# A change to a kernel

A Trainium2 kernel in Tile. Each change is traced through the code before it is run; then its result is given, and at the end why.

## The inputs

From the reference program:

~~~python
D_MODEL = 1024
BATCH = 1
SEQ = 256
DEPTH = 2
D_MIX = D_MODEL
RET_HEADS = 4
RET_HEAD_DIM = 128
RET_WIDTH = RET_HEADS * RET_HEAD_DIM
RET_CHUNK = 128
GDN_HEADS = 4
GDN_HEAD_DIM = 128
GDN_WIDTH = GDN_HEADS * GDN_HEAD_DIM
GDN_CHUNK = 64
CONV_K = 5
D_FF = 2816
MEM_LEN = 256
XATTN_HEADS = 4
XATTN_HEAD_DIM = D_MODEL // XATTN_HEADS
ROPE_BASE = 10000.0
NORM_EPS = 1e-6
N_SUBLAYERS = 4
IN_COLS = 4 * RET_WIDTH + 4 * GDN_WIDTH + 4 * GDN_HEADS
IN_SPLITS = (RET_WIDTH, 2 * RET_WIDTH, 3 * RET_WIDTH, 4 * RET_WIDTH,
             4 * RET_WIDTH + 3 * GDN_WIDTH, 4 * RET_WIDTH + 4 * GDN_WIDTH,
             4 * RET_WIDTH + 4 * GDN_WIDTH + 2 * GDN_HEADS)
DEPTH_2 = 1
CHUNK = 64
D_MIX_2 = D_MODEL
N_GROUPS = 4
GW = D_MIX_2 // N_GROUPS
HEAD_DIM = 64
N_HEADS_GROUP = GW // HEAD_DIM
ATTN_LEFT_CHUNKS = 8
N_BAND = ATTN_LEFT_CHUNKS + 1
REL_CLIP = 256
ATTN_SCALE = HEAD_DIM ** -0.5
NEG_INF = -1e30
RWKV_W_RANK = 32
RWKV_A_RANK = 32
RWKV_G_RANK = 64
LRU_CONV = 4
def setup_inputs(seed=0):
    out = dict(first_inputs(seed))
    for name, value in second_inputs(seed + 1).items():
        if name != "x":
            out[name + "_2"] = value
    return out
def setup_inputs(seed=0):
    import zlib
    import numpy as np
    out = dict(_drawn_inputs(seed))
    spreads = {}
    factors = {'gdn_norm': 3.545,
     'norm_mix_post_2': 2.952,
     'norm_mlp_pre_2': 2.791,
     'norm_mlp_post_2': 3.252,
     'attn_rel_bias_2': 5.705,
     'hgrn_norm_2': 5.191,
     'rwkv_w2_2': 4.658,
     'rwkv_a0_2': 5.795,
     'rwkv_ln_w_2': 5.56,
     'rwkv_ln_b_2': 25.096,
     'lru_conv_b_2': 28.24,
     'lru_wa_2': 139.944,
     'lru_ba_2': 200.0,
     'lru_bx_2': 200.0,
     'lru_wx_2': 34.208,
     'lru_lambda_2': 25.224,
     'lru_conv_w_2': 8.0}
    for name, (base, spread) in spreads.items():
        noise = np.random.default_rng([zlib.crc32(name.encode()), seed]).standard_normal(out[name].shape)
        drawn = base * np.exp(spread * noise) if base else spread * noise
        out[name] = __import__('jax').numpy.asarray(drawn.astype(out[name].dtype))
    for name, factor in factors.items():
        out[name] = (out[name] * factor).astype(out[name].dtype)
    return out
~~~

## The kernel

This version passes the check below. Parts that the changes do not touch are left out, as marked.

~~~python
import math
from contextlib import ExitStack
import numpy as np
import concourse.bass as bass
import concourse.tile as tile
from concourse import mybir
F32 = mybir.dt.float32
F32R = mybir.dt.float32r
U32 = mybir.dt.uint32
I32 = mybir.dt.int32
AF = mybir.ActivationFunctionType
ALU = mybir.AluOpType
AX = mybir.AxisListType
PSUM = bass.MemoryType.PSUM
EPS = 1e-6
DM = 1024
# ... lines 17 to 33 left out
GGRAM = 2.4
GTOK = 2.4
GDEC = 1.0
GAB = 1.0
GMAT = 1.2
# ... lines 39 to 44 stand in the diff
POOLN = 2
FB = ((0, 3), (1, 0), (1, 3))
W2COLS = [2048, 2176, 1792, 1920, 2304, 2432, 2560, 1024, 1152, 768, 896, 0, 128, 256, 384, 2688, 2816, 2944, 3072, 512, 640]
W2OUT = [0, 1, 6, 7, 2, 3, 4, 5]
def unit_plan():
    plan = {}
    def cols(key, arr, l, n0, nw):
        nk = 1024 // nw
        for u in range(8 // nk):
            plan[key + (u,)] = (arr, l, u * nk * 128, nk, n0, nw)
    def rows(key, arr, l, k0, n):
        for u in range(n):
            plan[key + (u,)] = (arr, l, k0 + u * 128, 1, 0, 1024)
    for l in range(2):
        for s in (1, 2):
            for j, (f0, fw) in enumerate(FBLK):
                cols((f"ffn{s}_gate", l, j), f"ffn{s}_gate", l, f0, fw)
                cols((f"ffn{s}_up", l, j), f"ffn{s}_up", l, f0, fw)
                rows((f"ffn{s}_down", l, j), f"ffn{s}_down", l, f0, fw // 128)
        for j in range(8):
            cols(("w_in", l, j), "w_in", l, j * 512, 512)
# ... lines 66 to 70 left out
    for j in range(5):
        for u in range(4):
            plan["mix2", j, u] = ("w_in_2", 0, u * 256, 2, W2COLS[j * 4:j * 4 + 4], 512)
    plan["mix2v", 0] = ("w_in_2", 0, 0, 8, W2COLS[20:21], 128)
    cols(("mix2t",), "w_in_2", 0, 1280, 512)
    for i, k in enumerate(W2OUT):
        plan["w_out2", i] = ("w_out_2", 0, k * 128, 1, 0, 1024)
# ... lines 78 to 80 left out
    return plan
# ... lines 82 to 88 left out
def pack(inputs):
    g = {k: np.asarray(v) for k, v in inputs.items()}
    a = {k: g[k] for k in ("norm_pre", "norm_post", "mem_norm", "gdn_norm")}
    a["x"], a["mem"] = g["x"][0], g["mem"][0]
    wst = np.empty((len(PLAN), 128, 1024), np.float32)
    for i, (nm, l, k0, nk, n0, nw) in enumerate(PLAN.values()):
        w = g[nm][l, k0:k0 + nk * 128]
# ... lines 96 to 98 left out
    a["wab"] = np.ascontiguousarray(g["w_in"][:, :, 4096:].reshape(2, 8, 128, 16).transpose(0, 2, 1, 3)).reshape(2, 128, 128)
# ... lines 100 to 108 left out
def pack2(g, a):
    n = lambda k: g[k + "_2"][0]
    cols = []
    def add(name, v, w=1):
        PV[name] = (sum(c.shape[1] for c in cols), w)
        v = v.reshape(-1, 128, w).transpose(1, 0, 2)
        cols.append(v.reshape(128, -1))
# ... lines 116 to 127 left out
    a["lora"] = z2[:, :768].copy()
# ... lines 129 to 145 left out
def constants():
# ... lines 147 to 155 left out
    for d in range(2):
        for b in LEVELS:
# ... lines 158 to 160 left out
            lv.append(((i[:, None] // (2 * b) == cm[None] // (2 * b)) & (rowhalf[:, None] == 1 - d)).astype(f))
    c["lvl"] = np.concatenate(lv, 1)
    p = []
    for d in range(2):
        r, cc = (m, t) if d == 0 else (t, m)
        p.append(((t // 2 == m // 2) & (cc < r)).astype(f) - np.eye(128, dtype=f))
# ... lines 167 to 178 left out
    for b in HLEV:
        hm.append((t // (2 * b) == m // (2 * b)) & ((t // b) % 2 == 0) & ((m // b) % 2 == 1))
# ... lines 181 to 184 left out
def interleave(k, main, fill, gain=1.0, gated=False):
    main = k.stream(main, "m")
    credit = 0.0
    for slack in main:
        if gated:
            k.after_main = k.last
        credit += slack * gain
        while credit > 0:
            c = next(fill, None)
            if c is None:
                credit = 0.0
                break
            credit -= c
    k.after_main = None
def rep(t, n):
    return t.rearrange("p (o c) -> p o c", o=1).to_broadcast([128, n, t.shape[1]])
def drain(gen):
    for _ in gen:
        pass
# ... lines 204 to 212 left out
def mixed(main, side, rate):
    t = 0.0
    for c in main:
        yield c
        t += c
        if t > rate:
            t = 0.0
            yield 0.5 * (next(side, None) or 0.0)
def chain(*gens):
    for g in gens:
        yield from g
class K:
    marks = None
    def __init__(self, ctx, tc, A, out):
        self.tc, self.nc, self.A, self.out = tc, tc.nc, A, out
        p = lambda n, b, **k: ctx.enter_context(tc.tile_pool(name=n, bufs=b, **k))
        self.cst = p("cst", 1)
# ... lines 230 to 233 left out
        self.hp = p("hp", HP)
        self.cp = p("cp", CP)
        self.sm = p("sm", 12)
        self.accp = p("acc", 4, space=PSUM)
# ... lines 238 to 249 stand in the diff
        nc.vector.memset(self.one, 1.0)
        self.lnsc = self.tab(1)
        nc.vector.memset(self.lnsc, math.log(128 ** -0.5))
# ... lines 253 to 258 stand in the diff
            if st == "m" and HIGH:
                with self.tc.high_priority(offset=HIGH):
                    c = next(gen, None)
            else:
                c = next(gen, None)
            self.st = old
# ... lines 265 to 270 left out
    def gate(self, ins):
        if self.anchor is not None:
            self.order_after(ins, self.anchor)
    def mark(self, label):
        if self.marks is not None:
            self.marks.append((int(self.nc.get_next_instruction_name()[2:]), label))
    def tab(self, w):
        self.used += w
        assert self.used <= self.tables.shape[1]
        return self.tables[:, self.used - w:self.used]
    def const(self, name, w):
        t = self.tab(w)
        self.gate(self.nc.sync.dma_start(t, self.A[name]))
        return t
# ... lines 285 to 290 stand in the diff
        return self.wp.tile([128, 512], dt, name=name, tag="w")
    def c(self, name, dt=F32):
        return self.cp.tile([128, 512], dt, name=name, tag="c")
# ... lines 294 to 299 stand in the diff
            return self.mbank()
        return self.accp.tile([128, 512], F32, name=name, tag="acc")
    def tbank(self):
        if self.st == "m":
            return self.bank()
        return self.trp.tile([128, 512], F32, name="tr", tag="tr")
    def mbank(self):
        return self.mmp.tile([128, 512], F32, name="mm", tag="mm")
    def bc(self, ap, w):
        return ap.rearrange("(o n) -> o n", o=1).to_broadcast([128, w])
    def bcast(self, ap, name):
        t = self.q(name)
        self.gate(self.nc.sync.dma_start(t, self.bc(ap, DM)))
        return t
    def split(self, raw, h, l, eng=None, scale=None):
        if scale is None:
            a = self.nc.scalar.copy(h, raw)
# ... lines 317 to 322 left out
    def plan(self, key, n):
        self.order += [key + (u,) for u in range(n)]
    def fetch(self):
        key = self.order.pop(0)
        raw = self.raw.tile([128, 1024], F32, name="raw")
        self.nc.sync.dma_start(raw, self.A["wst"][UIDX[key]])
# ... lines 329 to 332 left out
        for i, after in zip(self.split(raw, h, l, self.nc.gpsimd if pooled else None), self.behind or ()):
            if not pooled:
                self.order_after(i, after)
        self.queue.append((key, h, l))
    def units(self, key, n, u0=0):
        r = []
        while len(self.queue) < n + 4 and self.order:
            self.fetch()
        for u in range(n):
            k, h, l = self.queue.pop(0)
            assert k == key + (u0 + u,), (k, key)
            r.append((h, l))
        return r
# ... lines 346 to 353 left out
    def place(self, ins):
        if self.st == "m":
# ... lines 356 to 367 left out
    def newT(self, n=2):
        f = lambda nm: [self.q(nm, F32R).rearrange("p (a b) -> p a b", a=4) for _ in range(n)]
        return f("xh"), f("xl")
    def put(self, ps, T, c0, n, t, scale=None):
# ... lines 372 to 377 left out
    def toT(self, src, T, c0, n, t, scale=None):
        ps = self.tbank()
# ... lines 380 to 384 left out
    def normT(self, src, wb, T, t):
        nc = self.nc
        ss = self.small(2, "ss")
        for g in range(2):
            nc.scalar.activation(self.junk, src[:, g * 512:g * 512 + 512], AF.Square, accum_out=ss[:, g:g + 1])
        s1 = self.small(1, "s1")
        nc.gpsimd.tensor_tensor(out=s1, in0=ss[:, 0:1], in1=ss[:, 1:2], op=ALU.add)
        rs = self.rsqrt(s1, 1.0 / DM, EPS)
        for g in range(2):
            sl = slice(g * 512, g * 512 + 512)
            u = self.w("u")
            nc.vector.scalar_tensor_tensor(out=u, in0=src[:, sl], scalar=rs, in1=wb[:, sl], op0=ALU.mult, op1=ALU.mult)
            self.toT(u, T, g * 4, 4, t)
    def post(self, t, banks, wb, half):
        nc = self.nc
        ss = self.small(2, "ss2")
        for g in range(2):
            nc.scalar.activation(self.junk, banks[g], AF.Square, accum_out=ss[:, g:g + 1])
# ... lines 403 to 405 left out
        rs = self.rsqrt(s1, f / DM, f * EPS)
        for g in range(2):
            d = self.w("pd")
            sl = slice(g * 512, g * 512 + 512)
# ... lines 410 to 418 stand in the diff
            self.mm3(ps[:, :fw], *self.lhs(T, k, t), H[:, sl], L[:, sl], k == 0, k == 7)
            if k % 2 == 1 and k < 7:
                yield 1.3 * fw / 512
            if k == 3 and mid:
                mid()
        use(ps)
        yield 1.3 * fw / 512
    def proj(self, t, T, units, fw=512):
        r = []
        drain(self.proj_g(t, T, units, r.append, fw))
        return r[0]
    def projT_g(self, T, units, c, use, bank=None):
        ps = (bank or self.mbank)()
        for k in range(8):
            H, L = units[k // 2]
            sl = slice((k % 2) * 512 + c * 128, (k % 2) * 512 + (c + 1) * 128)
            self.mm3(ps[:, :256], H[:, sl], L[:, sl], T[0][k // 4][:, k % 4], T[1][k // 4][:, k % 4], k == 0, k == 7)
            if k == 3:
                yield 1.3
        use(ps[:, :256])
        yield 1.3
    def down_g(self, banks, t, T, units, k0, nk, first, last, gouter=False):
        def one(f, g):
            H, L = units[f]
# ... lines 443 to 455 left out
    def out_early(self, key, n, T, wpost, order=range(8)):
        wpost()
        self.obanks = [[self.tbank(), self.tbank()], [self.mbank(), self.mbank()]]
        us = self.units(key, n)
        for f in range(n):
            for t in range(2):
                for g in range(2):
                    H, L = us[f]
# ... lines 464 to 466 left out
    def out_late(self, key, n, T, wpost, after, order=range(8)):
        us = self.units(key, 8 - n, n)
        for t in range(2):
            drain(self.down_g(self.obanks[t], t, T, us, order[n:], 8 - n, False, True, True))
            self.post(t, self.obanks[t], wpost(), False)
            after(t)
    def linear_out_g(self, t, us, T, wpost, after, order=range(8)):
        wpost()
        banks = [self.bank(), self.bank()]
        yield from self.down_g(banks, t, T, us, order, 8, True, True, True)
        self.post(t, banks, wpost(), False)
        after(t)
    def ffn_plan(self, l, s):
        nm = f"ffn{s}"
        for j, (f0, fw) in enumerate(FBLK):
# ... lines 482 to 488 stand in the diff
        accs = [[self.bank() for g in range(2)] for t in range(2)]
        hp = [None]
        def act(t, pg, pu, fw):
            if t == 0:
                hp[0] = self.newT(1)
            s_ = self.w("sg")
            nc.scalar.activation(s_[:, :fw], pg[:, :fw], AF.Silu)
            h = self.w("hf")
            nc.vector.tensor_tensor(out=h[:, :fw], in0=pu[:, :fw], in1=s_[:, :fw], op=ALU.mult)
            self.toT(h, hp[0], 0, fw // 128, t)
            return hp[0]
        for j, (f0, fw) in enumerate(FBLK):
            n = fw // 128
            first, last = j == 0, j == len(FBLK) - 1
# ... lines 503 to 508 stand in the diff
            if first or last:
                g0 = self.proj(0, T, gu, fw)
                uu = self.units((nm + "_up", l, j), n)
                u0 = self.proj(0, T, uu, fw)
                hT = act(0, g0, u0, fw)
                g1 = self.proj(1, T, gu, fw)
                du = self.units((nm + "_down", l, j), n)
                if last:
                    dn(0, hT)
                u1 = self.proj(1, T, uu, fw)
                act(1, g1, u1, fw)
                if last:
                    self.post(0, accs[0], wpost(), True)
                    after(0)
# ... lines 523 to 525 left out
                if last:
                    self.post(1, accs[1], wpost(), True)
                    after(1)
            else:
                g0 = self.proj(0, T, gu, fw)
                g1 = self.proj(1, T, gu, fw)
                uu = self.units((nm + "_up", l, j), n)
                u0 = self.proj(0, T, uu, fw)
                hT = act(0, g0, u0, fw)
                u1 = self.proj(1, T, uu, fw)
                act(1, g1, u1, fw)
                du = self.units((nm + "_down", l, j), n)
                dn(0, hT)
                dn(1, hT)
    def rotary_tables(self):
        nc, A = self.nc, self.A
        pi = self.tab(2).bitcast(I32)
        nc.sync.dma_start(pi, A["positions"])
# ... lines 544 to 550 left out
        for t in range(2):
# ... lines 552 to 559 left out
            sn = self.tab(64)
            nc.scalar.activation(sn, ang, AF.Sin)
            cs = self.tab(64)
# ... lines 563 to 565 left out
            self.sin.append(sn)
            self.cos.append(cs)
    def flip(self, src, name):
        dst = self.q(name, F32R)
        for t in range(2):
            ps = self.bank("tp")
            self.transposes(ps, src[:, t * 512:t * 512 + 512].bitcast(F32), 4)
            self.nc.scalar.copy(dst[:, t * 512:t * 512 + 512], ps)
        return dst
    def tri_inverse(self, Mr, d, out):
        nc = self.nc
        v8 = lambda t: t.rearrange("p (h c) -> p h c", h=8)
        Y = self.q("Y", F32R)
# ... lines 579 to 581 left out
        for li, b in enumerate(LEVELS):
# ... lines 583 to 594 left out
            Y = self.flip(X, "Y")
# ... lines 596 to 602 left out
        P1s = self.cp.tile([128, 1024], F32R, name="P1s", tag="p1s", bufs=2)[:, :576]
        nc.scalar.copy(P1s[b, 64:], P1[b])
        if d:
            nc.scalar.copy(P1s[b, :64], P1[b, :64])
# ... lines 607 to 614 left out
        out.append(Y)
    def solve(self, Yv, Mv, op, R, Rr, w, n):
        nc = self.nc
        S = [slice(h * n, h * n + n) for h in range(4)]
        ps = self.bank("W")
        for h in range(4):
            self.mm(ps[:, S[h]], Yv(h), Rr[:, S[h]])
        nc.scalar.copy(w, ps[:, :4 * n])
        yield 1.2
        for it in range(REFINE):
# ... lines 625 to 628 left out
            nc.vector.tensor_tensor(out=r_, in0=R, in1=ps[:, :4 * n], op=op)
            yield 2.0
            ps = self.bank("dW")
            for h in range(4):
                self.mm(ps[:, S[h]], Yv(h), r_[:, S[h]])
# ... lines 634 to 644 stand in the diff
        tri = self.tri
# ... lines 646 to 653 stand in the diff
        nc.sync.dma_start(par[:, 8:16], self.bc(A["alog"][l], 8))
        nc.sync.dma_start(par[:, 16:24], self.bc(A["lgam"][l], 8))
        nw = self.small(1, "gdnw")
        nc.sync.dma_start(nw, A["gdn_norm"][l].rearrange("(p o) -> p o", o=1))
        nc.vector.tensor_scalar(out=nw, in0=nw, scalar1=0.5, scalar2=None, op0=ALU.mult)
        cw = self.small(60, "cw")
        nc.sync.dma_start(cw, A["conv"][l])
        nega = self.small(8, "nega")
        self.st = "m"
        zz = self.q("zz")
        self.st = "f"
        gs, betas, ngc, egcs, egts, negs = {}, {}, {}, {}, {}, {}
        E = [None, None]
        def z_use(t):
            return lambda ps: self.silu2(zz[:, t * 512:t * 512 + 512], ps)
        def ab():
            v2 = lambda x: x.rearrange("p (t c) -> p t c", t=2)
            pb = lambda x: x.rearrange("p (o c) -> p o c", o=1).to_broadcast([128, 2, 8])
            ps = self.bank("ab")
            for t in range(2):
                for k in range(8):
                    sl = slice(k * 16, k * 16 + 16)
                    self.mm3(ps[:, t * 16:t * 16 + 16], *self.lhs(T, k, t), wabh[:, sl], wabl[:, sl], k == 0, k == 7)
            yield 1.0
            z = self.small(32, "z16")
            p2 = v2(ps[:, :32])
            nc.vector.tensor_tensor(out=v2(z)[:, :, :8], in0=p2[:, :, :8], in1=pb(par[:, :8]), op=ALU.add)
            nc.vector.tensor_scalar(out=v2(z)[:, :, 8:], in0=p2[:, :, 8:], scalar1=-1.0, scalar2=None, op0=ALU.mult)
            e = self.small(32, "e16")
            nc.scalar.activation(e, z, AF.Abs)
            nc.scalar.activation(e, e, AF.Exp, scale=-1.0)
            e = self.log1p_small(e, 32)
            sp = self.small(32, "sp16")
            nc.vector.scalar_tensor_tensor(out=sp, in0=z, scalar=0.0, in1=e, op0=ALU.max, op1=ALU.add)
            g = self.small(16, "g8")
            nc.vector.tensor_tensor(out=v2(g), in0=v2(sp)[:, :, :8], in1=pb(nega), op=ALU.mult)
            b = self.small(16, "beta")
            nc.scalar.activation(v2(b), v2(sp)[:, :, 8:], AF.Exp, scale=-1.0)
            yield 4.0
            ps = self.bank("cum")
            for t in range(2):
                gs[t], betas[t] = g[:, t * 8:t * 8 + 8], b[:, t * 8:t * 8 + 8]
                for d in range(2):
                    c, o = gs[t][:, d * 4:d * 4 + 4], t * 16 + d * 4
                    self.mm(ps[:, o:o + 4], tri[:, d * 128:d * 128 + 128], c)
                    self.mm(ps[:, o + 8:o + 12], tri[:, 256 + d * 128:384 + d * 128], c)
            gc, ng = self.small(16, "ngc"), self.small(16, "negegc")
            nc.vector.tensor_scalar(out=v2(gc), in0=v2(ps[:, :32])[:, :, :8], scalar1=-1.0, scalar2=None, op0=ALU.mult)
            ee = self.small(32, "ee")
            nc.scalar.activation(ee, ps[:, :32], AF.Exp)
            nc.vector.tensor_scalar(out=v2(ng), in0=v2(ee)[:, :, :8], scalar1=-1.0, scalar2=None, op0=ALU.mult)
            for t in range(2):
                ngc[t], negs[t] = gc[:, t * 8:t * 8 + 8], ng[:, t * 8:t * 8 + 8]
                egcs[t], egts[t] = ee[:, t * 16:t * 16 + 8], ee[:, t * 16 + 8:t * 16 + 16]
            yield 1.0
        def decay():
            for d in range(2):
                E[d] = self.q("E")
                for t in range(2):
                    R = self.bank("R")
                    o = E[d][:, t * 512:t * 512 + 512]
                    self.mm(v4(R), self.identr, rep(self.madd[:, d * 128:d * 128 + 128], 4), True, False)
                    for h in H4:
                        c = d * 4 + h
                        self.mm(R[:, S4[h]], gs[t][:, c:c + 1].to_broadcast([128, 128]), tri[:, d * 128:d * 128 + 128], False, h == 3)
                    for h in H4:
                        c = d * 4 + h
                        nc.scalar.activation(o[:, S4[h]], R[:, S4[h]], AF.Exp, bias=ngc[t][:, c:c + 1])
# ... lines 722 to 732 stand in the diff
        def qkv(kinds):
            for kind, blk in kinds:
                us = self.units(("w_in", l, blk), 4)
                tl = self.q("conv")
# ... lines 737 to 739 left out
                for h in H4:
                    def use(ps, h=h):
                        c0 = ((blk - 4) * 4 + h) * 5
                        o = tl[:, h * 256:h * 256 + 256]
                        st = self.h("st")
                        nc.scalar.copy(st, ps)
                        nc.scalar.activation(o, st, AF.Copy, scale=cw[:, c0 + 2:c0 + 3])
                        for i in (0, 1, 3, 4):
# ... lines 748 to 750 left out
                            eng.scalar_tensor_tensor(out=o[:, lo:hi], in0=st[:, lo + d:hi + d], scalar=cw[:, c0 + i:c0 + i + 1],
                                                     in1=o[:, lo:hi], op0=ALU.mult, op1=ALU.add)
                    yield from self.projT_g(T, us, h, use)
# ... lines 754 to 764 left out
                                    self.mm(ssp[kind][:, c:c + 1], sq[:, hh * 256 + t * 128:hh * 256 + t * 128 + 128], self.one)
        nrm = {}
        def norms(kind):
            ssb = self.small(8, "ssb")
# ... lines 769 to 776 stand in the diff
            us = self.units(("w_in", l, 3), 4)
            rg.append(self.q("rg"))
            for t in range(2):
                yield from self.proj_g(t, T, us, lambda ps: self.silu2(rg[0][:, t * 512:t * 512 + 512], ps))
            us = self.units(("w_in", l, 2), 4)
            rv.append(self.q("rv"))
            for t in range(2):
                yield from self.proj_g(t, T, us, lambda ps: nc.scalar.copy(rv[0][:, t * 512:t * 512 + 512], ps))
        def ret_proj():
# ... lines 786 to 789 left out
            def mid():
                while late:
                    late.pop(0)()
            for kind, blk in (("q", 0), ("k", 1)):
                us = self.units(("w_in", l, blk), 4)
                RT[kind] = self.q("rT")
                for t in range(2):
                    def use(ps):
# ... lines 798 to 802 left out
                        def fin(r_=r_, dst=v4(RT[kind])[:, :, t * 128:t * 128 + 128]):
                            tp = self.tbank()
                            self.transposes(tp, r_, 4)
                            nc.scalar.copy(dst, v4(tp))
                        late.append(fin)
                    yield from self.proj_g(t, T, us, use, mid=mid)
            mid()
        mT = []
        def retention():
            self.mark("ret2")
            rel = self.q("rel")
            self.gate(nc.sync.dma_start(rel, A["rel"]))
            PT = []
            for h in H4:
# ... lines 817 to 819 left out
                nc.scalar.activation(d_, rel[:, :512], AF.Copy, scale=par[:, 16 + h:17 + h])
                nc.vector.scalar_tensor_tensor(out=d_, in0=rel[:, 512:], scalar=par[:, 20 + h:21 + h], in1=d_, op0=ALU.mult, op1=ALU.add)
                nc.scalar.activation(d_, d_, AF.Exp, bias=self.lnsc)
                ps = self.mbank()
# ... lines 824 to 827 left out
                PT.append(p_)
                yield 0.9
            mT.append(self.newT())
            for t in range(2):
                ps = self.mbank()
                st = self.small(24, "bst")
                mv = self.small(8, "mv")
                for h in H4:
                    for j in range(2):
                        self.mm(ps[:, S4[h]], PT[h][:, j * 256 + t * 128:j * 256 + t * 128 + 128], rv[0][:, j * 512 + h * 128:j * 512 + h * 128 + 128], j == 0, j == 1)
                    nc.vector.bn_stats(st[:, h * 6:h * 6 + 6], ps[:, S4[h]])
                    nc.vector.bn_aggr(mv[:, h * 2:h * 2 + 2], st[:, h * 6:h * 6 + 6])
                yield 1.7
                mv2 = mv.rearrange("p (h two) -> p h two", two=2)
                rs = self.rsqrt(mv2[:, :, 1], 4.0, 4 * EPS, 4)
                y = self.w("ry")
                for h in H4:
                    nc.vector.tensor_scalar(out=y[:, S4[h]], in0=ps[:, S4[h]], scalar1=mv[:, h * 2:h * 2 + 1], scalar2=rs[:, h:h + 1], op0=ALU.subtract, op1=ALU.mult)
# ... lines 846 to 860 stand in the diff
        Mn, Mr, At, Y, cc = {}, {}, {}, ([], []), []
        kt, vn = [None], [None]
        rnk = self.small(8, "rnk")
        def gram():
# ... lines 865 to 868 left out
            for t in range(2):
                nk = n_[:, t * 4:t * 4 + 4]
                nc.vector.reciprocal(rnk[:, t * 4:t * 4 + 4], nk)
                nc.vector.tensor_scalar(out=rnk[:, t * 4:t * 4 + 4], in0=rnk[:, t * 4:t * 4 + 4], scalar1=0.5, scalar2=None, op0=ALU.mult)
                n2 = self.small(4, "nk2")
                nc.vector.tensor_tensor(out=n2, in0=nk, in1=nk, op=ALU.mult)
                c = self.small(8, "cc")
                for d in range(2):
                    nc.vector.tensor_tensor(out=c[:, d * 4:d * 4 + 4], in0=betas[t][:, d * 4:d * 4 + 4], in1=n2, op=ALU.mult)
                cc.append(c)
            for t in range(2):
# ... lines 880 to 885 left out
                for d in range(2):
                    M = Mn[d][:, ts_]
                    for h in H4:
                        nc.vector.scalar_tensor_tensor(out=M[:, S4[h]], in0=G[:, S4[h]], scalar=cc[t][:, d * 4 + h:d * 4 + h + 1],
# ... lines 890 to 893 left out
        def qk():
            for t in range(2):
# ... lines 896 to 900 left out
                for d in range(2):
                    At[d] = E[d]
                    a_ = e_ = E[d][:, t * 512:t * 512 + 512]
                    for h in H4:
                        nc.vector.scalar_tensor_tensor(out=a_[:, S4[h]], in0=Q[:, S4[h]], scalar=cc[t][:, d * 4 + h:d * 4 + h + 1],
                                                       in1=e_[:, S4[h]], op0=ALU.mult, op1=ALU.mult)
                yield 1.0
        def tok():
            kt[0], vn[0] = self.q("kt"), self.q("vn")
            for t in range(2):
                kp = self.bank("kp")
                sc = self.small(4, "ksc")
                nc.vector.tensor_tensor(out=sc, in0=egts[t][:, t * 4:t * 4 + 4], in1=cc[t][:, t * 4:t * 4 + 4], op=ALU.mult)
# ... lines 914 to 919 left out
                for h in H4:
                    sl = slice(h * 256 + t * 128, h * 256 + t * 128 + 128)
                    self.tr(vp[:, S4[h]], F["v"][:, sl])
                    nc.scalar.activation(vn[0][:, S4[t * 4 + h]], vp[:, S4[h]], AF.Copy, scale=rnk[:, t * 4 + h:t * 4 + h + 1])
# ... lines 924 to 926 left out
        def apply(d, t, R, Rr):
# ... lines 928 to 930 left out
            yield from self.solve(lambda h: Y[d][0][:, sl(h)], lambda h: Mn[d][:, sl(h)], ALU.subtract, R, Rr, W[d][:, t * 512:t * 512 + 512], 128)
        def chunks(d):
# ... lines 933 to 935 left out
            nc.scalar.copy(vr, va)
            yield from apply(d, ta, va, vr)
# ... lines 938 to 941 left out
            nc.scalar.copy(S, ps)
# ... lines 943 to 950 left out
            nc.scalar.copy(rr_, rhs)
# ... lines 952 to 958 left out
            yield from apply(d, tb, rhs, rr_)
        def gdn_out(t):
# ... lines 961 to 969 left out
            for h in H4:
                nc.scalar.activation(self.junk[:, S4[h]], o[:, S4[h]], AF.Square, accum_out=ms[:, h:h + 1])
# ... lines 972 to 981 left out
            self.toT(y, mT[0], 4, 4, t, nw)
            yield 0.5
        interleave(self, gram(), fill, GGRAM)
        self.mark("levels")
        interleave(self, rr(self.tri_inverse(Mr[0], 0, Y[0]), self.tri_inverse(Mr[1], 1, Y[1])), fill, GAIN)
        while not late_ok:
            next(fill)
        self.mark("qk")
        interleave(self, chain(tok(), qk()), fill, GTOK)
        self.mark("chunks")
        interleave(self, rr(chunks(0), chunks(1)), fill, CGAIN, True)
        while not mT:
            next(fill)
        self.mark("gdn out")
        interleave(self, rr(gdn_out(0), gdn_out(1)), fill, CGAIN, True)
        self.mark("rest")
# ... lines 998 to 1035 stand in the diff
            for c in range(4):
                yield from self.projT_g(T, us, c, lambda ps: nc.scalar.activation(QT[j][:, c * 256:c * 256 + 256], ps, AF.Copy, scale=1.0 / 16))
            qdone.add(j)
        def att(t, j):
            while j not in qdone:
                yield 0.7
            sc = self.bank("sc")
            for hh in range(2):
                for c in range(2):
                    self.mm(sc[:, hh * 256:hh * 256 + 256], QT[j][:, (hh * 2 + c) * 256 + t * 128:(hh * 2 + c) * 256 + t * 128 + 128],
                            KT[j][:, (hh * 2 + c) * 256:(hh * 2 + c) * 256 + 256], c == 0, c == 1)
# ... lines 1047 to 1050 left out
            sm = self.small(2, "psum")
            for hh in range(2):
                sl = slice(hh * 256, hh * 256 + 256)
                nc.scalar.activation(p_[:, sl], sc[:, sl], AF.Exp, bias=mx[:, hh:hh + 1], accum_out=sm[:, hh:hh + 1])
            rc = self.small(2, "rc")
            nc.vector.reciprocal(rc, sm)
# ... lines 1057 to 1063 left out
            nc.scalar.copy(pt, tp)
# ... lines 1065 to 1068 left out
            for hh in range(2):
                for dc in range(2):
                    c = hh * 2 + dc
                    for m in range(2):
                        self.mm(op[:, c * 128:c * 128 + 128], V[m][:, j * 512 + c * 128:j * 512 + c * 128 + 128],
# ... lines 1074 to 1080 stand in the diff
        ou = self.units(("xattn_o", l), 8)
        for t in range(2):
            drain(self.linear_out_g(t, ou, oT, wpost, after))
    def mix2_plan(self):
        self.plan(("mix2t",), 4)
        for j in range(5):
            self.plan(("mix2", j), 4)
        self.plan(("mix2v",), 1)
        self.plan(("w_out2",), 8)
# ... lines 1090 to 1107 left out
    def mix2_consts(self):
        nc, A = self.nc, self.A
        self.pv = self.tab(A["pv"].shape[1])
        nc.sync.dma_start(self.pv, A["pv"])
        k = self.k2 = {}
        new = lambda name, w: k.setdefault(name, self.tab(w))
# ... lines 1114 to 1152 left out
    def mix2_tables(self):
# ... lines 1154 to 1159 left out
        nc.sync.dma_start(self.rst, self.A["rst"])
        nc.sync.dma_start(self.lrubd, self.A["lrubd"])
    def mix2(self, T, wpost, after):
        nc, A, k2 = self.nc, self.A, self.k2
# ... lines 1164 to 1168 left out
        V = nc.vector.tensor_tensor
# ... lines 1170 to 1173 left out
        mT = []
        self.st = "m"
# ... lines 1176 to 1185 left out
        self.st = "f"
        IG = self.q("IG")
        def ig_use(t):
            def f(ps):
                nc.scalar.copy(IG[:, t * 256:t * 256 + 256], ps[:, :256])
                self.silu2(IG[:, 512 + t * 256:768 + t * 256], ps[:, 256:512])
            return f
        us = self.units(("mix2t",), 4)
        for t in range(2):
            drain(self.proj_g(t, T, us, ig_use(t)))
# ... lines 1196 to 1198 left out
        def shift(dst, mi):
            def use(ps):
                st = self.h("st")
# ... lines 1202 to 1212 left out
        def block(j):
            if j < 5:
                us = self.units(("mix2", j), 4)
# ... lines 1216 to 1218 left out
            else:
                us = self.units(("mix2v",), 1)
# ... lines 1221 to 1230 left out
        drain(block(0))
# ... lines 1232 to 1408 left out
        def head_stats(src, eps, centred):
            if centred:
                st, mv = self.small(24, "bst"), self.small(8, "mv")
# ... lines 1412 to 1450 left out
        def attention():
# ... lines 1452 to 1457 left out
            for t, hs in ((0, (0, 2, 1, 3)), (1, (0, 2)), (1, (1, 3))):
# ... lines 1459 to 1473 left out
                sm = self.small(4, "asm")
# ... lines 1475 to 1498 left out
        def conv_use(f):
            def use(ps):
                st = self.h("st")
# ... lines 1502 to 1509 left out
        def gelu2(out):
            def use(ps):
# ... lines 1512 to 1553 left out
        def hgrn():
# ... lines 1555 to 1594 left out
            for lv, b in enumerate(HLEV):
# ... lines 1596 to 1600 left out
                if b == 64:
# ... lines 1602 to 1614 left out
                    for o in range(2):
# ... lines 1616 to 1619 left out
                        nc.scalar.copy(A8[:, o * 256:o * 256 + 256], ps[:, :256])
                else:
                    V(out=bl(x_)[:, :, 1], in0=bl(c_)[:, :, 1], in1=ref, op=ALU.subtract)
                ACT(x_, x_, AF.Exp)
                V(out=bl(x_)[:, :, 0], in0=bl(x_)[:, :, 0], in1=bl(k_)[:, :, 0], op=ALU.mult)
# ... lines 1625 to 1629 left out
            for t in range(2):
# ... lines 1631 to 1637 left out
                nc.scalar.copy(o[:, :256], ps[:, :256])
                _, rs = head_stats(o, 16 * EPS, False)
# ... lines 1640 to 1646 left out
                self.putc(ps, mT, 2, 2, t)
                yield 1.0
        def fill_all():
            yield from b1
            yield from block(2)
            hg = self.stream(hgrn(), "h")
            yield from mixed(chain(block(3), block(4), block(5)), hg, HRATE)
            self.mark("m2 side")
            mT.extend(self.newT())
            self.side = True
            yield from rr(self.stream(rr(attention(), lru()), SIDE), hg)
            yield from self.out_early(("w_out2",), 6, mT, wpost, W2OUT)
        fill = fill_all()
        interleave(self, rw_prep(), fill, GAIN2)
        self.mark("m2 mats")
        interleave(self, rw_mats(), fill, GMAT)
        self.mark("m2 levels")
        interleave(self, self.tri_inverse(P["Mr"], 0, YY), fill, GLEV2)
        self.mark("m2 chunks")
        interleave(self, rw_chunks(), fill, G2C, G2G)
        self.mark("m2 out")
        while not mT:
            next(fill)
        interleave(self, rr(rw_out(0), rw_out(1)), fill, G2C, G2G)
        self.mark("m2 rest")
        drain(fill)
        self.mark("w_out2")
        self.out_late(("w_out2",), 6, mT, wpost, after, W2OUT)
# ... lines 1675 to 1678 left out
    def mlp_plan(self):
        for j in range(8):
            self.plan(("mlp1", j), 4)
            self.plan(("mlp2", j), 4)
    def mlp(self, T, wpost, after):
# ... lines 1684 to 1686 left out
        for j in range(8):
            last = j == 7
            if last:
                wpost()
            us = self.units(("mlp1", j), 4)
            hT = self.newT(1)
# ... lines 1693 to 1698 left out
            for t in range(2):
                act(t, self.proj(t, T, us))
            us = self.units(("mlp2", j), 4)
            for t in range(2):
                drain(self.down_g(accs[t], t, hT, us, 0, 4, j == 0, last, last))
                if last:
                    self.post(t, accs[t], wpost(), False)
                    after(t)
    def mixer_tables(self):
        nc = self.nc
# ... lines 1709 to 1715 stand in the diff
        self.lvl = self.const("lvl", 640)
        self.pair = self.const("pair", 256)
        self.rotary_tables()
    def run(self, nsub=10):
        A, nc = self.A, self.nc
# ... lines 1721 to 1734 left out
        norm = lambda l, s, w: self.bcast(A[two[s, w]] if l == 2 else A["norm_" + w][l, s], "w" + w)
        for g in range(2):
            nc.sync.dma_start(self.x[0][:, g * 512:g * 512 + 512], A["x"][:128, g * 512:g * 512 + 512])
        self.anchor = None
        self.ident = self.const("ident", 128)
        wp = norm(*subs[0], "pre")
        self.fetch()
        nc.sync.dma_start(self.x[1], A["x"][128:])
        T = self.newT()
# ... lines 1744 to 1750 stand in the diff
            if (l, s) == (2, 0):
                self.mix2_tables()
            nT = []
            bw = {}
            def po(l=l, s=s, i=i, bw=bw):
# ... lines 1756 to 1760 left out
            if i + 1 < len(subs):
                def after(t, bw=bw, nT=nT, nl=subs[i + 1]):
                    if t == 0:
                        nT.extend(self.newT())
                    self.normT(self.x[t], bw["pre"], nT, t)
                    if t == (nl in FB):
                        self.behind = self.put_
            else:
                def after(t):
                    for g in range(2):
                        nc.sync.dma_start(self.out[t * 128:(t + 1) * 128, g * 512:g * 512 + 512], self.x[t][:, g * 512:g * 512 + 512])
# ... lines 1772 to 1780 stand in the diff
def kernel(**inputs):
    from concourse import bacc
    from concourse.bass_utils import run_bass_kernel_spmd
    arrays = {"in_" + k: np.ascontiguousarray(v) for k, v in pack(inputs).items()}
    nc = bacc.Bacc("TRN2", target_bir_lowering=False, num_devices=1)
    A = {k[3:]: nc.dram_tensor(k, v.shape, mybir.dt.from_np(v.dtype), kind="ExternalInput").ap() for k, v in arrays.items()}
    out = nc.dram_tensor("out", (256, DM), F32, kind="ExternalOutput").ap()
    with tile.TileContext(nc, auto_bufs=True, schedule_with_timeline_sim=True) as tc, ExitStack() as ctx:
        K(ctx, tc, A, out).run()
    r = run_bass_kernel_spmd(nc, [arrays], core_ids=[0])
    return np.asarray(r.results[0]["out"]).reshape(1, 256, DM)
~~~

## The check

Each version is built for the chip and then run in the instruction-level simulator with its race detector on. The run must end, and the outputs must be finite and agree with the reference within bounds. A version can fail by a data race, a semaphore race, a deadlock, NaN or inf, wrong values, a read of memory that it has not written, or a refusal by the build. The simulator fills memory that was never written with NaN and refuses most reads of bytes that still belong to an earlier tile. Tile gives a tile its slot at its first write; tiles of one tag take their slots in the order in which the code first writes them, while other ready work may be reordered; a deadlock over slots is found when the kernel is built. The race detector takes semaphore waits and drains, with what follows from them, as order. Queue order serves between TensorE's matmuls and transposes, except in the row-tile case below; on another engine it does not order a compute instruction's write after an earlier compute instruction's read, whatever the distance. It also counts as data races, when nothing orders them, two engines on one PSUM bank and 32-partition quadrant, reads included; two matmuls from different row tiles of one tiling mode into one bank and quadrant; and two Pool instructions in which different Q7 cores both read or both write the same 16 partitions, the cores being counted from each operand's start partition. A wait on an engine's compute instruction covers its earlier compute instructions. Most reads of SBUF or PSUM bytes last written under another tensor's name are refused, padding included.

## Change 1, to the kernel above

~~~diff
--- before.py
+++ after.py
@@ -39,6 +39,7 @@
 GLEV2 = 1.5
 HP = 2
 WP = 3
+LASTING = ('par', 'gdnw', 'cw', 'nega', 'g8', 'beta', 'ngc', 'negegc', 'ee', 'cc', 'rnk', 'nk2')
 CP = 6
 CPOOL = ""
 POOLED = ("w_in",)
@@ -238,12 +239,13 @@
         self.mmp = p("mmp", 2, space=PSUM)
         self.trp = p("trp", 2, space=PSUM)
         nc = self.nc
-        self.tables, self.used = self.cst.tile([128, 2200], F32, name="tables"), 0
+        self.tables, self.used = self.cst.tile([128, 7700], F32, name="tables"), 0
         self.x = []
         for t in range(2):
-            xt = self.cst.tile([128, DM], F32, name=f"x{t}")
-            self.x.append(xt)
-        self.junk = self.cst.tile([128, 512], mybir.dt.bfloat16, name="junk")
+            self.x.append(self.tab(DM))
+        self.junk = self.tab(256).bitcast(mybir.dt.bfloat16)
+        self.rtile = self.cst.tile([128, 1032], F32R, name="rtile")
+        self.keys = self.tab(2048)
         self.mhalf = self.tab(1)
         nc.vector.memset(self.mhalf, -0.5)
         self.one = self.tab(1)
@@ -253,6 +255,7 @@
         self.order, self.queue, self.nfetch, self.anchor, self.st = [], [], 0, None, "f"
         self.last = self.after_main = self.behind = None
         self.side = False
+        self.lasting = {}
     def stream(self, gen, st):
         while True:
             old, self.st = self.st, st
@@ -285,6 +288,19 @@
     def q(self, name, dt=F32):
         st = "m" if self.st == "m" else "f"
         return self.qp[st].tile([128, 1024], dt, name=name, tag="q" + st)
+    def own(self, name, dt, tag, bufs):
+        return self.cst.tile([128, 1024], dt, name=name, tag=tag, bufs=bufs)
+    def early_mem(self, l):
+        f = lambda nm: [self.own(nm, F32R, "memT", 4).rearrange("p (a b) -> p a b", a=4) for _ in range(2)]
+        mT = f("xh"), f("xl")
+        self.st = "m"
+        wb = self.bcast(self.A["mem_norm"][l], "wmem")
+        srcs = [self.q("mem") for _ in range(2)]
+        self.st = "f"
+        for t in range(2):
+            self.gate(self.nc.sync.dma_start(srcs[t], self.A["mem"][t * 128:(t + 1) * 128]))
+            self.normT(srcs[t], wb, mT, t)
+        return mT
     def w(self, name, dt=F32):
         if self.st in "sh":
             return self.wp.tile([128, 512], dt, name=name, tag="ws", bufs=WS)
@@ -294,6 +310,12 @@
     def h(self, name):
         return self.hp.tile([128, 256], F32, name=name, tag="h")
     def small(self, w, name="small"):
+        if name in LASTING:
+            if name not in self.lasting:
+                self.lasting[name] = [self.tab(2 * w), 0]
+            s = self.lasting[name]
+            s[1] ^= 1
+            return s[0][:, s[1] * w:s[1] * w + w]
         return self.sm.tile([128, w], F32, name=name, tag=f"s{w}{self.st}", bufs=8 if w <= 32 else 2)
     def bank(self, name="bank"):
         if self.st == "s":
@@ -410,9 +432,9 @@
             nc.vector.scalar_tensor_tensor(out=d, in0=banks[g], scalar=rs, in1=wb[:, sl], op0=ALU.mult, op1=ALU.mult)
             xg = self.x[t][:, sl]
             nc.vector.tensor_tensor(out=xg, in0=xg, in1=d, op=ALU.add)
-    def proj_g(self, t, T, units, use, fw=512, mid=None):
+    def proj_g(self, t, T, units, use, fw=512, mid=None, bank=None):
         nk = 1024 // fw
-        ps = self.mbank()
+        ps = (bank or self.mbank)()
         for k in range(8):
             H, L = units[k // nk]
             sl = slice((k % nk) * fw, (k % nk + 1) * fw)
@@ -482,7 +504,7 @@
             self.plan((nm + "_gate", l, j), fw // 128)
             self.plan((nm + "_up", l, j), fw // 128)
             self.plan((nm + "_down", l, j), fw // 128)
-    def ffn(self, l, s, T, wpost, after):
+    def ffn(self, l, s, T, wpost, after, side=None):
         nc = self.nc
         nm = f"ffn{s}"
         self.mark("ffn")
@@ -503,6 +525,8 @@
             gu = self.units((nm + "_gate", l, j), n)
             if j == TBJ and self.tri is None:
                 self.mixer_tables()
+            if j == 4 and side:
+                side()
             dn = lambda t, hT: drain(self.down_g(accs[t], t, hT, du, 0, n, first, last, last))
             if last:
                 wpost()
@@ -634,11 +658,14 @@
             nc.vector.tensor_tensor(out=w, in0=ps[:, :4 * n], in1=w, op=ALU.add)
             yield 1.2
     def mixer_plan(self, l):
-        for b in (7, 5, 3, 2, 4, 6, 0, 1):
+        for j in range(2):
+            self.plan(("xattn_k", l, j), 4)
+        for b in (5, 3, 2, 4, 6, 7, 0, 1):
             self.plan(("w_in", l, b), 4)
         self.plan(("w_out", l), 8)
-    def mixer(self, l, T, wpost, after):
+    def mixer(self, l, T, memT, wpost, after):
         nc, A = self.nc, self.A
+        KT = []
         H4 = range(4)
         S4 = [slice(h * 128, h * 128 + 128) for h in range(8)]
         v4 = lambda t, n=4: t.rearrange("p (h c) -> p h c", h=n)
@@ -646,8 +673,7 @@
         self.mark("ab")
         wab = self.small(128, "wab")
         nc.sync.dma_start(wab, A["wab"][l])
-        wabh = self.sm.tile([128, 128], F32R, name="wabh", bufs=1)
-        wabl = self.sm.tile([128, 128], F32R, name="wabl", bufs=1)
+        wabh, wabl = self.rtile[:, :128], self.rtile[:, 128:256]
         self.split(wab, wabh, wabl)
         par = self.small(24, "par")
         nc.sync.dma_start(par[:, 0:8], self.bc(A["dtb"][l], 8))
@@ -722,11 +748,8 @@
                     yield 2.0
         nc.scalar.activation(nega, par[:, 8:16], AF.Exp)
         nc.vector.tensor_scalar(out=nega, in0=nega, scalar1=-1.0, scalar2=None, op0=ALU.mult)
-        us = self.units(("w_in", l, 7), 4)
-        drain(self.proj_g(0, T, us, z_use(0)))
-        zg = self.proj_g(1, T, us, z_use(1))
-        interleave(self, ab(), zg, GAB)
-        drain(zg)
+        keys = self.mem_keys(l, *memT, KT)
+        interleave(self, ab(), keys, GAB)
         self.mark("qkv")
         F = {}
         ssp = {}
@@ -769,8 +792,9 @@
             nc.vector.tensor_copy(ssb, ssp[kind][:, :8])
             nrm[kind] = self.rsqrt(ssb, 1.0, 4 * EPS, 8)
         qg = qkv((("k", 5),))
-        interleave(self, decay(), qg, GDEC)
-        drain(qg)
+        early = chain(keys, qg)
+        interleave(self, decay(), early, GDEC)
+        drain(early)
         norms("k")
         RT, rv, rg = {}, [], []
         def ret_vg():
@@ -846,15 +870,18 @@
                 nc.gpsimd.tensor_tensor(out=y, in0=y, in1=rg[0][:, t * 512:t * 512 + 512], op=ALU.mult)
                 self.toT(y, mT[0], 0, 4, t)
                 yield 0.3
-        late_ok, memT = [], []
+        late_ok, again = [], []
         def fill_all():
             yield from ret_vg()
             yield from qkv((("q", 4), ("v", 6)))
             norms("q")
             late_ok.append(1)
+            us = self.units(("w_in", l, 7), 4)
+            for t in range(2):
+                yield from self.proj_g(t, T, us, z_use(t))
             yield from ret_proj()
             yield from retention()
-            memT.extend(self.mem_norm(l))
+            again.extend(self.mem_norm(l))
             yield from self.out_early(("w_out", l), 4, mT[0], wpost)
         self.mark("gram")
         fill = fill_all()
@@ -998,38 +1025,40 @@
         drain(fill)
         self.mark("w_out")
         self.out_late(("w_out", l), 4, mT[0], wpost, after)
-        return memT
-    def mem_norm(self, l):
+        return again, KT
+    def mem_norm(self, l, mT=None):
         nc, A = self.nc, self.A
         wb = self.bcast(A["mem_norm"][l], "wmem")
-        mT = self.newT()
+        mT = mT or self.newT()
         for t in range(2):
             src = self.q("mem")
             self.gate(nc.sync.dma_start(src, A["mem"][t * 128:(t + 1) * 128]))
             self.normT(src, wb, mT, t)
         return mT
     def xattn_plan(self, l):
-        for n in ("k", 0), ("k", 1), ("v", 0), ("q", 0), ("q", 1), ("v", 1):
+        for n in ("v", 0), ("q", 0), ("q", 1), ("v", 1):
             self.plan((f"xattn_{n[0]}", l, n[1]), 4)
         self.plan(("xattn_o", l), 8)
-    def xattn(self, l, T, mT, wpost, after):
+    def mem_keys(self, l, xh, xl, KT):
+        for j in range(2):
+            KT.append(self.keys[:, j * 1024:(j + 1) * 1024])
+            us = self.units(("xattn_k", l, j), 4)
+            for c in range(4):
+                yield from self.projT_g((xh, xl), us, c, lambda ps: self.nc.scalar.copy(KT[j][:, c * 256:c * 256 + 256], ps))
+    def xattn(self, l, T, mem, wpost, after):
         nc = self.nc
         self.mark("xattn")
+        mT, KT = mem
         self.st = "m"
-        KT = [self.q("KT") for _ in range(2)]
         V = [self.q("V") for _ in range(2)]
         QT = [self.q("QT") for _ in range(2)]
         self.st = "f"
         oT = self.newT()
         done, qdone = set(), set()
-        def kproj(j):
-            us = self.units(("xattn_k", l, j), 4)
-            for c in range(4):
-                yield from self.projT_g(mT, us, c, lambda ps: nc.scalar.copy(KT[j][:, c * 256:c * 256 + 256], ps), self.bank if j == 0 else None)
         def vproj(j):
             us = self.units(("xattn_v", l, j), 4)
             for t in range(2):
-                yield from self.proj_g(t, mT, us, lambda ps: nc.scalar.copy(V[t][:, j * 512:j * 512 + 512], ps))
+                yield from self.proj_g(t, mT, us, lambda ps: nc.scalar.copy(V[t][:, j * 512:j * 512 + 512], ps), bank=self.bank if j == 0 else None)
             done.add(j)
         def qproj(j):
             us = self.units(("xattn_q", l, j), 4)
@@ -1074,7 +1103,7 @@
                                 pt[:, (hh * 2 + m) * 128:(hh * 2 + m) * 128 + 128], m == 0, m == 1)
             self.put(op, oT, j * 4, 4, t)
             yield 0.5
-        fill = chain(kproj(0), kproj(1), vproj(0), qproj(0), qproj(1), vproj(1))
+        fill = chain(vproj(0), qproj(0), qproj(1), vproj(1))
         interleave(self, rr(*(att(t, j) for j in range(2) for t in range(2))), fill, XGAIN)
         drain(fill)
         self.mark("wo")
@@ -1709,7 +1738,7 @@
         self.tri = self.const("tri", 512)
         madd = self.w("madd0")
         nc.sync.dma_start(madd[:, :256], self.A["madd"])
-        rtab = self.cst.tile([128, 384], F32R, name="rtab")
+        rtab = self.rtile[:, 256:640]
         self.identr, self.madd = rtab[:, :128], rtab[:, 128:]
         nc.vector.tensor_copy(self.identr, self.ident)
         nc.vector.tensor_copy(self.madd, madd[:, :256])
@@ -1744,7 +1773,7 @@
         for t in range(2):
             self.normT(self.x[t], wp, T, t)
         self.tri = None
-        kv = None
+        kv, mem = None, []
         for i, (l, s) in enumerate(subs):
             if self.tri is None and s != 3 and (s or l == 2):
                 self.mixer_tables()
@@ -1772,9 +1801,9 @@
             if l == 2:
                 (self.mix2 if s == 0 else self.mlp)(T, po, after)
             elif s == 0 or s == 3:
-                self.ffn(l, 1 if s == 0 else 2, T, po, after)
+                self.ffn(l, 1 if s == 0 else 2, T, po, after, (lambda: mem.append(self.early_mem(l))) if s == 0 else None)
             elif s == 1:
-                kv = self.mixer(l, T, po, after)
+                kv = self.mixer(l, T, mem.pop(), po, after)
             else:
                 self.xattn(l, T, kv, po, after)
             T = nT
~~~

### Trace

**Step 1, the hunks in order.**
- `LASTING`: twelve names of small operands.
- `K.__init__`: `tables` goes from 2200 to 7700 columns. `x0`, `x1`, `junk` and `keys` become slices of it; `rtile` is new (F32R, 1032 columns).
- `self.lasting`: a dict of two-way slots.
- `own`, `early_mem`: tag `memT`, 4 slots; three `qm` tiles.
- `small`: a listed name alternates between two table slices.
- `proj_g`: a `bank` argument.
- `ffn`: `side` runs at `j == 4`.
- `mixer_plan`, `xattn_plan`: the `xattn_k` units move, and so does `w_in` block 7.
- `mixer`: `wabh`, `wabl` sit in `rtile`; keys replace the z projection beside `ab()`; z moves into `fill_all`.
- `mem_norm`, `mem_keys`, `xattn`: keys come from `self.keys`; `vproj(0)` takes `self.bank`.
- `mixer_tables`: `rtab` is `rtile[:, 256:640]`.
- `run`: the list `mem`, and the new arguments.

**Step 2, do the table columns suffice?** Two x slices take 2048, `junk` 256, `keys` 2048. Lasting widths are 24+1+60+8+16+16+16+16+32+8+8+4 = 209, doubled 418. Growth is 4770. The old tables passed an assert at 2200, so at most 6970 are used, under 7700. `used` only grows and each `tab` returns its own range, so no two of these overlap.

**Step 3, SBUF space.** `tables` adds 5500 × 4 = 22000 bytes and drops x (8192) and `junk` (1024). `rtile` is 4128 against 1536 + 1024. `memT` adds 16384. Net growth is 12784 + 1568 + 16384 = 30736 bytes per partition. The sizes of `qp`, `raw` and the split-unit pool are left out, so the total cannot be formed. This stays a risk.

**Step 4, two-way slots.** Can a live value be overwritten? `cc` is requested for t=0 (index 1) and t=1 (index 0); both stay live to `qk` and `tok`, and nothing asks again until layer 1. `nk2` has the same pattern and dies inside its loop. `ee`, `ngc`, `negegc`, `g8` and `beta` are asked once per mixer with both t inside, width 16 or 32. `par`, `cw`, `gdnw`, `nega` and `rnk` are asked once per mixer. In layer 1, the single names use the other half, while `cc` reuses halves after every layer 0 reader in code. The dependencies come from access history on the tile, so the later write waits. Each visible name keeps one width. Hidden callers cannot be judged.

**Step 5, unit order.** The plan gives `xattn_k` 0, 1, then blocks 5, 3, 2, 4, 6, 7, 0, 1, then `w_out`. Code takes `mem_keys` j=0 and j=1. `chain(keys, qg)` finishes keys before block 5. Then `ret_vg` takes 3 and 2, `qkv` takes 4 and 6, z takes 7, `ret_proj` takes 0 and 1. If `ab()` ends first, `drain(early)` completes keys. Xattn takes v0, q0, q1, v1 and then o, as planned. The assert in `units` holds.

**Step 6, `early_mem`.** D_FF is 2816 and a block is at most 512 wide, so `FBLK` has at least six entries and `j == 4` is reached. It runs once in each layer's first ffn, and `mem.pop()` takes one. Four `memT` tiles are requested: two xh, two xl. Their columns are written by `normT` for g=0,1 and t=0,1 before `mem_keys` reads all eight k and 256 rows. Layer 1 writes its `memT` tiles after layer 0's key matmuls, which are the last readers of layer 0's. Does `qm` run dry? Three tiles are asked (`wmem` and two `mem`), whereas the old xattn held six; at this point xattn's own have had their last read. The two source DMAs write whole tiles before `normT`. PSUM: the four accumulator banks are `accs`, while `toT` takes `tbank`, in the separate `trp` pool, so no wait on a live accumulator arises.

**Step 7, moved z.** `zz` is requested under `m` but gets its slot at first write, now after `E`, gram and part of the levels. Could the later claim block a slot cycle? Under the old order `zz` was already live at this point and stayed live to `gdn_out`; at each point in code the new live set is the old one or the old one minus `zz`. The claim therefore finds the slot the old code kept occupied. Written before read? `mT` fills only in `retention`, which follows both `proj_g(..., z_use(t))` calls in `fill_all`, and `while not mT: next(fill)` precedes `gdn_out`. Both 512-column halves are written. This closes.

**Step 8, keys.** `KT[j]` is `self.keys[:, j*1024:(j+1)*1024]`. Trip j=0, c=0 writes columns 0–255; j=1, c=3 writes 1792–2047. The lambda reads `j` and `c` when `use(ps[:, :256])` is called, before either moves on. `att` reads up to column (hh*2+c)*256+256 = 1024 of each. Layer 1 overwrites after layer 0's `att`, a tracked write after read. The matmul operand stays F32 in SBUF.

**Step 9, return shapes.** `again.extend(self.mem_norm(l))` turns a pair into a two-element list; `mT, KT = mem` unpacks `(again, KT)`. `vproj` indexes `T[0][k // 4]`, which fits. `mem_keys(l, *memT, KT)` receives xh and xl.

**Step 10, `rtile` and `junk`.** Columns 0–127 and 128–255 are written by `split` before `ab()` reads them; 256–639 come from `mixer_tables`. They are disjoint, all F32R, under one name. Columns 640–1031 are never read. `junk` is 256 fp32 columns seen as bf16: 1024 bytes, 512 elements, matching `self.junk` as output for 512 inputs if the view rescales the last dimension. The printed code only shows equal-size casts, so this rests on the library. The base is 2048 fp32 columns in, and the Trainium skill's SBUF page asks only element alignment.

**Step 11, PSUM in xattn.** `vproj(0)` now takes two whole banks in turn through `self.bank`, in the place `kproj(0)` took four in turn. Each is evacuated by a ScalarE copy before its tile is released. The PSUM page's hazard, two engines in one bank and quadrant, is met by dependencies on the bank tile. V for j=0 lands in columns 0–511 and for j=1 in 512–1023.

**Step 12, weighing.** No fault is followed to a failure. Remaining doubts are the 30 KiB growth against unseen pools, the bf16 view, and hidden callers of a `LASTING` name. The riskiest new access is the late first write of `zz`, closed by `while not mT: next(fill)` and by a live set no larger than before. The expected result is a pass, with a build refusal over space as the likeliest alternative.

Verdict before the run: it passes the check (chance of passing: 77 in 100).

### Result

The version passed the check.

## Why change 1 passed

A near version read memory that it had not written, or went out of bounds:

~~~text
RuntimeError: Attempt to read data for sbuf tensor tables_91 (id: 6) accessed memory that's uninitialized
~~~

From that version to this one:

~~~diff
--- before.py
+++ after.py
@@ -793,7 +793,7 @@
             nrm[kind] = self.rsqrt(ssb, 1.0, 4 * EPS, 8)
         qg = qkv((("k", 5),))
-        interleave(self, decay(), chain(keys, qg), GDEC)
-        drain(keys)
-        drain(qg)
+        early = chain(keys, qg)
+        interleave(self, decay(), early, GDEC)
+        drain(early)
         norms("k")
         RT, rv, rg = {}, [], []
~~~

The place that could most easily break is the hand-over of a half-used generator. `keys` is started beside `ab()`. It is then continued through `chain(keys, qg)` beside `decay()`, where `interleave` may stop while `keys` is suspended.

In the near version the chain was an unnamed argument. When `interleave` returned, nothing held it, so Python closed it. A close inside `yield from g` also closes the generator it delegates to. `drain(keys)` then found a finished generator and emitted nothing.

The remaining column blocks of `self.keys`, a slice of `tables`, were never written. `att` later multiplies with `KT[j]`. That fits the message: a read of `tables_91` that is "uninitialized". Likely the stop fell in the trip j=1, since a stop in j=0 would leave the j=1 units queued and trip the assert in `units`. The message does not name the columns.

Here `early = chain(keys, qg)` keeps the chain alive, and `drain(early)` resumes the suspended `keys` and then runs `qg`. The earlier `interleave(self, ab(), keys, GAB)` is safe because the name `keys` holds the generator.

The deciding rule is Python's generator close, seen in the code. The checker's rule on unwritten memory only reports it.

On a chip. No chip run of this version is shown, and a pass in the simulator leaves that open.

The trace in hindsight. Step 5 decided it: "If `ab()` ends first, `drain(early)` completes keys" is true and is the closing line. The step did not ask what happens to a chain that nothing names. Step 12 ranked the late write of `zz` as the riskiest access, while the near version failed on the key table. Recounted: 209 doubled is 418, growth 4770, at most 6970 columns, and 30736 bytes for `tables`, `rtile` and `memT`. Step 3 calls that the net growth but leaves out what the `sm` pool gives back when the `LASTING` names leave it, such as the two 60-column slots of `cw` if no unprinted line asks for that width.

The result settles the space doubt, the bf16 view of `junk` and the hidden callers of a `LASTING` name, as far as the check reaches. Steps 3 and 4 left the space and the callers to unprinted lines, and step 10 left the view to the library. Step 7 placed the first write of `zz` after "part of the levels", and this point is not shown by the printed code.

To carry over. When a change passes a partly consumed generator through a wrapper such as `chain`, check that a name holds the wrapper until it is drained. Otherwise its closing also closes the inner generator, and a later drain of the inner one silently emits nothing.
